# A change to a kernel

A Trainium2 kernel in Tile for eight cores. Each change is traced through the code before it is run; then its result is given, and at the end why.

## The inputs

From the reference program:

~~~python
D_MODEL = 2048
BATCH = 1
SEQ = 512
DEPTH = 1
MEM_LEN = 256
HEAD_DIM = 64
A_WIDTH = 3 * D_MODEL // 8
A_HEADS = A_WIDTH // HEAD_DIM
A_PATTERNS = ((128, 1), (512, 4), (2048, 16))
B_WIDTH = D_MODEL // 4
B_HEADS = B_WIDTH // HEAD_DIM
BLOCK_Q = 128
C_HEADS = 4
C_VW = 3 * D_MODEL // 8
C_DV = C_VW // C_HEADS
C_DK = C_DV // 2
C_KW = C_HEADS * C_DK
C_GATE_RANK = 16
C_GATE_TAU = 16.0
C_CHUNK = 64
MIX_WIDTH = A_WIDTH + B_WIDTH + C_VW
PROJ_SPLITS = (A_WIDTH, A_WIDTH, A_WIDTH, B_WIDTH, B_WIDTH, B_WIDTH, B_HEADS, C_KW, C_KW, C_VW, C_VW, C_GATE_RANK)
PROJ_WIDTH = sum(PROJ_SPLITS)
CROSS_HEADS = 4
CROSS_DH = 128
CROSS_WIDTH = CROSS_HEADS * CROSS_DH
D_FF = ((8 * D_MODEL // 3 + 127) // 128) * 128
CONV_W = 3
REL_BUCKETS = 32
REL_MAX_DIST = 2048
EPS = 1e-6
kernel_name = 'hybrid_dilated_fox_gla_block'
_drawn_inputs = setup_float32
def setup_float32(seed: int = 0) -> dict:
    key = jax.random.key(0)
    ks = jax.random.split(key, 21)
    def nrm(k, shape, scale):
        return jax.random.normal(k, shape, jnp.float32) * scale
    def gain(k, shape):
        return 1.0 + 0.05 * jax.random.normal(k, shape, jnp.float32)
    return {
        'x': nrm(ks[0], (BATCH, SEQ, D_MODEL), 1.0),
        'mem': nrm(ks[1], (BATCH, MEM_LEN, D_MODEL), 1.0),
        'rel_table': nrm(ks[2], (REL_BUCKETS, A_HEADS), 0.5),
        'mem_norm': gain(ks[3], (D_MODEL,)),
        'norm_final': gain(ks[4], (D_MODEL,)),
        'norm_mix': gain(ks[5], (DEPTH, D_MODEL)),
        'w_in': nrm(ks[6], (DEPTH, D_MODEL, PROJ_WIDTH), D_MODEL ** -0.5),
        'f_bias': 3.0 + nrm(ks[7], (DEPTH, B_HEADS), 0.1),
        'c_gate_w2': nrm(ks[8], (DEPTH, C_GATE_RANK, C_KW), C_GATE_RANK ** -0.5),
        'c_gate_b': nrm(ks[9], (DEPTH, C_KW), 0.1),
        'c_norm': gain(ks[10], (DEPTH, C_DV)),
        'w_out': nrm(ks[11], (DEPTH, MIX_WIDTH, D_MODEL), MIX_WIDTH ** -0.5),
        'norm_cross': gain(ks[12], (DEPTH, D_MODEL)),
        'w_cq': nrm(ks[13], (DEPTH, D_MODEL, CROSS_WIDTH), D_MODEL ** -0.5),
        'w_ckv': nrm(ks[14], (DEPTH, D_MODEL, 2 * CROSS_WIDTH), D_MODEL ** -0.5),
        'w_co': nrm(ks[15], (DEPTH, CROSS_WIDTH, D_MODEL), CROSS_WIDTH ** -0.5),
        'norm_ffn': gain(ks[16], (DEPTH, D_MODEL)),
        'w_up': nrm(ks[17], (DEPTH, D_MODEL, 2 * D_FF), D_MODEL ** -0.5),
        'conv_w': nrm(ks[18], (DEPTH, CONV_W, D_FF), CONV_W ** -0.5),
        'conv_b': nrm(ks[19], (DEPTH, D_FF), 0.02),
        'w_down': nrm(ks[20], (DEPTH, D_FF, D_MODEL), D_FF ** -0.5),
    }
def setup_float32(seed=0):
    import zlib
    import numpy as np
    out = dict(_drawn_inputs(seed))
    spreads = {}
    factors = {'mem_norm': 7.73,
     'f_bias': 54.48,
     'c_gate_b': 3.45,
     'c_norm': 2.95,
     'norm_cross': 8.0,
     'conv_b': 36.901,
     'norm_ffn': 8.0}
    for name, (base, spread) in spreads.items():
        noise = np.random.default_rng([zlib.crc32(name.encode()), seed]).standard_normal(out[name].shape)
        drawn = base * np.exp(spread * noise) if base else spread * noise
        out[name] = __import__('jax').numpy.asarray(drawn.astype(out[name].dtype))
    for name, factor in factors.items():
        out[name] = (out[name] * factor).astype(out[name].dtype)
    return out
def setup_inputs():
    return {k: jnp.asarray(v).astype(jnp.bfloat16) for k, v in setup_float32(0).items()}
~~~

## The kernel

This version passes the check below. Parts that the changes do not touch are left out, as marked.

~~~python
import math
import numpy as np
import ml_dtypes
import concourse.bass as bass
from concourse import mybir
G = 2
S, D, KT = 512, 2048, 16
R = S // G
NB = R // 128
NCH = R // 64
RO = R // 8
EPS = 1e-6
# ... lines 13 to 16 left out
BF = mybir.dt.bfloat16
HF = mybir.dt.float16
F32 = mybir.dt.float32
# ... lines 20 to 30 left out
def _bucket(dist):
    d = np.maximum(dist, 1).astype(np.float32)
    large = 16 + (np.log(d / 16) / math.log(2048 / 16) * 16).astype(np.int32)
    return np.where(dist < 16, dist, np.minimum(large, 31)).astype(np.int32)
def _bias_tables():
    t = np.zeros((3, 34, 640), np.float32)
    t[:, 32] = NEG
    for n, top in enumerate((511, 383, 511)):
        for u in range(639):
            d = top - u
            if 0 <= d < S:
                c = int(d <= 128) + int(d % 4 == 0) + int(d % 16 == 0)
                if c:
                    t[n, _bucket(np.array([d]))[0], u] = 1.0
                    hi = np.float32(ml_dtypes.bfloat16(math.log(c)))
# ... lines 46 to 48 left out
class Plan:
    HOP = 0.12
    def __init__(self):
        self.free = {}
        self.flags = {}
        self.slots = {}
        self.ready = 0.0
        self.last = None
        self.queue = []
        self.dma = 0.0
        self.bias = 0.0
    def issue(self, engine, cost, latency=0.0):
        start = max(self.free.get(engine, 0.0), self.ready + (self.HOP if self.last != engine else 0.0))
# ... lines 62 to 69 stand in the diff
            self.dma = max(self.dma, at) + cost
            if f:
                self.flags[f] = self.dma + 2.0
            if f and f == flag:
                break
    def eta(self, flag):
        if flag in self.flags:
            return self.flags[flag]
        t = self.dma
        for at, cost, f in self.queue:
            t = max(t, at) + cost
            if f == flag:
                return t + 2.0
        return None
    def send(self, cost):
        t = self.ready + 0.8
        self.drain(t + 1.0)
        self.dma = max(self.dma, t) + cost
        return self.dma + 1.5
    def add(self, flag, at=None):
        self.flags[flag] = self.ready if at is None else at
    def spawn(self, gen):
        self.threads.append([self.ready, self.last, gen, None, 0.0])
    def run(self, *gens):
        self.threads = threads = [[0.0, None, *(g if isinstance(g, tuple) else (0.0, g))] for g in gens]
        threads[:] = [[t, e, g, None, bias] for t, e, bias, g in threads]
        while threads:
            best = key = None
            for t in threads:
                blocked, at = t[3], t[0]
                if blocked is not None:
# ... lines 101 to 103 left out
                    else:
# ... lines 105 to 107 left out
                        at = max(at, *etas)
                now = self.free.get("PE", 0.0)
                k = ((max(at, now) if t[4] > 0 else at + t[4]), t[4]) if at <= now else (at, t[4])
                if best is None or k < key:
                    best, key = t, k
            assert best is not None, [t[3] for t in threads]
            if isinstance(best[3], tuple):
                for f in best[3]:
                    if f not in self.flags:
                        self.drain(0.0, f)
                best[0] = max([best[0]] + [self.flags[f] for f in best[3]])
            self.ready, self.last, best[3] = best[0], best[1], None
# ... lines 120 to 124 left out
            best[0], best[1] = self.ready, self.last
            if isinstance(r, float):
                best[0] = max(best[0], r)
            elif r is not None:
                best[3] = r
class Engine:
    def __init__(self, real, name, plan):
        self._real, self._name, self._plan = real, name, plan
    def __getattr__(self, op):
# ... lines 134 to 136 left out
        def call(*a, **k):
# ... lines 138 to 143 left out
            if self._name == "PE":
                cost = max(n * 0.52e-3 * (4 if op == "matmul" and k["rhs"].dtype == F32 else 1), 0.03)
            elif self._name == "ACT":
                cost, latency = 0.1 + n * 0.84e-3, 0.12
            elif self._name == "POOL":
                cost = 0.1 + n * 1.1e-3
            else:
                src = k.get("in_", k.get("in0", a[1] if len(a) > 1 else None))
                fast = op in ("tensor_copy", "tensor_scalar") and src.space != bass.MemoryType.PSUM
                cost = 0.07 + n * (0.55e-3 if fast else 1.04e-3)
            self._plan.issue(self._name, cost, latency)
# ... lines 155 to 159 left out
def _kernel(tc, ins, outs):
    nc = tc.nc
    F = Plan()
    pool, sync = nc.gpsimd, nc.sync
    pe, dve, act = Engine(nc.tensor, "PE", F), Engine(nc.vector, "DVE", F), Engine(nc.scalar, "ACT", F)
    gp = Engine(nc.gpsimd, "POOL", F)
# ... lines 166 to 171 stand in the diff
    causal_c = nc.inline_tensor(causal.astype(bf16), name="causal_c")
    triu_c = nc.inline_tensor(np.triu(np.ones((64, 64), np.float32)), name="triu_c")
    sel_np = np.zeros((4, 64, 8), np.float32)
    for m in range(4):
        sel_np[m, :, 2 * m:2 * m + 2] = 1.0
    sel_c = nc.inline_tensor(sel_np, name="sel_c")
# ... lines 178 to 181 left out
    const_guard, cp = enter("const", "left")
    wq_guard, wqp = enter("wq", "left")
    pb_guard, pb = enter("attn", "left")
    pa_guard, p1 = enter("proj", "right")
    psum_guard = tc.psum_pool(name="ps", bufs=1)
    pp = psum_guard.__enter__()
    COUNT = {"big": 3, "att": 3, "gla": 2}
    F.slots = {t: [0.0] * n for t, n in COUNT.items()}
    F.slots.update({t: [0.0] for t in ("cross",)})
    def plain(tag, shape, dt, name):
        return pp.tile(shape, dt, tag=tag, bufs=COUNT[tag], name=name)
    def slot(tag, shape, dt, name):
# ... lines 194 to 197 left out
        if t > F.ready:
            F.ready = t
# ... lines 200 to 209 left out
    def glp(shape, dt=F32, name="gla"):
        return slot("gla", shape, dt, name)
    def give(tag):
        F.slots[tag].append(F.ready)
    def wait(*flags):
        if not all(f in F.flags for f in flags):
            yield flags
        F.ready = max([F.ready] + [F.flags[f] for f in flags])
    def until(t):
        if t > F.ready:
            yield float(t)
# ... lines 221 to 225 left out
    def enter_exchange(stream, outs, sems):
        aps = [t[:] for t in outs]
        with tc.collective(replica_groups=GROUPS, shared_outs=aps, sems=sems, stream=stream) as cc:
            cc.wait_entry_barrier(synchronizes=aps)
        return [cc, list(cc.sems)]
    ALL, EACH = dict(repeat="R p f -> S p R f"), dict(rearrange="R p S f -> S p R f")
    def send(block, cost, *parts):
        cc, slots = block
# ... lines 234 to 238 left out
        return F.send(cost)
    def gather(block, dst, src):
        return send(block, size(dst[:]) * 2 / 0.36e6, (dst, src[:], ALL))
# ... lines 242 to 245 left out
    def copy(e, out, in_, scale=None):
        if e is act:
            act.activation(out, in_, ACTF.Copy, scale=1.0 if scale is None else scale)
        elif scale is None:
            dve.tensor_copy(out, in_)
        else:
            dve.tensor_scalar(out=out, in0=in_, scalar1=scale, scalar2=None, op0=ALU.mult)
    wT = [p1.tile([128, KT, 128], BF, name=f"wT{i}") for i in range(3)]
    wT.append(p1.tile([128, KT, 112], BF, name="wT3"))
    wT.append(p1.tile([128, KT, 97], BF, name="wT4"))
    wRc = p1.tile([128, KT, 192], BF, name="wRc")
    O_QA, O_KA, O_VA, O_QB, O_KB, O_VB, O_F = 0, 768, 1536, 2304, 2816, 3328, 3840
    O_CQ, O_CK, O_CV, O_CR, O_GL = 3848, 4232, 4616, 5384, 6152
    ident = cp.tile([128, 128], HF, name="ident")
    identb = p1.tile([128, 128], BF, name="identb")
    grows = cp.tile([32, 128], BF, name="grows")
    gcols = cp.tile([128, 4, KT], BF, name="gcols")
    gains = {n: gcols[:, i, :] for i, n in enumerate(("norm_mix", "mem_norm", "norm_cross", "norm_ffn"))}
    side_t = wqp.tile([128, 2, D], BF, tag="w_co0", bufs=1, name="side")
# ... lines 265 to 267 left out
    pid = sync.partition_id()
    apid = act.partition_id()
    pair = pid // 2
    for b in range(4):
        e, i = ((sync, pid), (act, apid))[b % 2]
        e.dma_start(out=xo[16 * b:16 * b + 16, :], in_=ins["x"][0, bass.ds(i * 16 + b * 128, 16), :])
    sync.dma_start(out=side[64:96, :], in_=ins["mem"][0, bass.ds(pid * 32, 32), :])
    act.dma_start(out=identb[:], in_=identb_c[:, :])
    act.dma_start(out=gains["norm_mix"], in_=ins["norm_mix"][0].rearrange("(p k) -> p k", k=KT))
    act.preload_act_table_set(TABLE)
    act.dma_start(out=gains["mem_norm"], in_=ins["mem_norm"].rearrange("(p k) -> p k", k=KT))
    for i, n in enumerate(("norm_cross", "norm_ffn")):
# ... lines 280 to 293 stand in the diff
    col(wT[3], 96, 16, slice(O_GL, O_GL + 16), "w3")
    col(wT[4], 0, 96, bass.ds(pair * 96 + O_CK, 96))
    qA = pb.tile([64, S], HF, name="qA")
    kA = pb.tile([128, S], HF, name="kA")
    qH = pb.tile([128, G, R // 2], HF, name="qH")
# ... lines 299 to 301 left out
    Cc = [pb.tile([97, R + 1], F32, name=f"Cc{g}") for g in range(G)]
    states = pb.tile([96, G * NCH + 1, 96], F32, name="states")
    eAB = [pb.tile([128, 8, R], HF, name=f"eAB{g}") for g in range(G)]
    eC = [pb.tile([96, 8, R], HF, name=f"eC{g}") for g in range(G)]
# ... lines 306 to 312 stand in the diff
    a2a = [cp.tile([128, 8, 2 * RO], HF, name=f"a2a{g}") for g in range(G)]
    a_outs = [t[:] for t in (*xg, xm, kvT, *ssaC, *eC, *eAB, *eH, *a2a)]
    a_block = tc.collective(replica_groups=GROUPS, shared_outs=a_outs, sems=32, stream="a")
    acc = a_block.__enter__()
    xa = [acc, list(acc.sems)]
# ... lines 318 to 320 left out
    rel = cp.tile([34, 2], BF, name="rel")
    dve.memset(rel[:], 1.0)
    oh = [pb.tile([34, 640], BF, tag=t, bufs=1, name="oh") for t in ("sg", "osb")]
    fb_b = cp.tile([128, 1], BF, name="fb_b")
    cw2 = cp.tile([16, 96], BF, name="cw2")
    cgb_b = cp.tile([96, 1], BF, name="cgb_b")
    cn_bc = cp.tile([64, 96], BF, name="cn_bc")
    cmask = pb.tile([128, 512], BF, name="cmask")
    triu = cp.tile([64, 64], F32, name="triu")
    sel = cp.tile([64, 8], F32, name="sel")
    with nc.allow_non_contiguous_dma(reason="small vectors"):
        pool.dma_start(out=rel[0:32, 0:1], in_=ins["rel_table"][:, bass.ds(ppid, 1)])
        pool.dma_start(out=rel[0:32, 1:2], in_=ins["rel_table"][:, bass.ds(ppair + 8, 1)])
        pool.dma_start(out=oh[0][:], in_=onehot_c[0, :, :])
        pool.dma_start(out=oh[1][:], in_=onehot_c[bass.ds(phalf + 1, 1), :, :].rearrange("a p r -> (a p) r"))
        pool.dma_start(out=ident[:], in_=ident_c[:, :])
        pool.dma_start(out=cw2[:], in_=ins["c_gate_w2"][0, :, bass.ds(ppair * 96, 96)])
        pool.dma_start(out=cgb_b[:], in_=ins["c_gate_b"][0, bass.ds(ppair * 96, 96)].unsqueeze(1))
        pool.dma_start(out=fb_b[:], in_=ins["f_bias"][0:1, bass.ds(ppid, 1)].to_broadcast([128, 1]))
        pool.dma_start(out=triu[:], in_=triu_c[:, :])
        pool.dma_start(out=cmask[:], in_=causal_c[:, :])
        pool.dma_start(out=cn_bc[:], in_=ins["c_norm"][0:1, bass.ds(phalf * 96, 96)].to_broadcast([64, 96]))
        pool.dma_start(out=sel[:], in_=sel_c[bass.ds(ppair, 1), :, :].rearrange("a p r -> (a p) r"))
    acc.wait_entry_barrier(synchronizes=a_outs)
    a_block.__exit__(None, None, None)
    onesb = cp.tile([128, 128], BF, name="onesb")
    dve.memset(onesb[:], 1.0)
    eps_t = cp.tile([128, 1], F32, name="eps_t")
    dve.memset(eps_t[:], EPS)
    onesf = cp.tile([128, 128], F32, name="onesf")
    dve.memset(onesf[:], 1.0)
    fb = cp.tile([128, 1], F32, name="fb")
    cgb = cp.tile([96, 1], F32, name="cgb")
    toe = [pb.tile([128, 512], F32, name=f"toe{h}") for h in range(2)]
    pidv = dve.partition_id()
    halfv = pidv % 2
    halfa = apid % 2
    w_cq = wqp.tile([128, KT, 512], BF, name="w_cq")
# ... lines 359 to 366 stand in the diff
        col(wRc, 96, 96, bass.ds(pid * 96 + O_CR, 96), "wc", after)
        col(wT[2], 0, 64, bass.ds(pid * 64 + O_QB, 64))
        col(wT[2], 64, 64, bass.ds(pid * 64 + O_KB, 64), "w2")
        for t, o in ((0, O_QA), (1, O_KA)):
            col(wT[t], 0, 64, bass.ds(pid * 64 + o, 64))
            col(wT[t], 64, 64, bass.ds(pair * 64 + (o + 512), 64), f"w{t}")
        yield from wait("toe_out")
        wRa = W["a"] = p1.tile([128, KT, 192], BF, tag="wRa", bufs=1, name="wRa")
        col(wRa, 0, 64, bass.ds(pid * 64 + O_VA, 64))
        col(wRa, 64, 64, bass.ds(pair * 64 + (O_VA + 512), 64))
        col(wRa, 128, 64, bass.ds(pid * 64 + O_VB, 64), "wa")
        bulk_load(wck, ins["w_ckv"][0].rearrange("(p k) c -> p k c", k=KT), 1.56, "wck")
        wout = ins["w_out"][0]
        bulk_load(woH[:], wout[512:768, :].rearrange("(r p) c -> p r c", p=64), 0.4)
        t = pb.tile([128, 2, 8, 256], BF, name="wo")
        bulk_load(t[0:64, 0], wout[0:512, :].rearrange("(r p) c -> p r c", p=64), 0.8)
        bulk_load(t[64:128, 0], wout[768:1280, :].rearrange("(r p) c -> p r c", p=64), 0.8)
        bulk_load(t[0:96, 1], wout[1280:2048, :].rearrange("(r p) c -> p r c", p=96), 1.2, "wo")
        wo["AB"], wo["C"] = t[:, 0], t[0:96, 1]
        yield from wait("sss0")
        for k in range(0, KT, 4):
            if k == CQ:
# ... lines 389 to 394 stand in the diff
            sync.dma_start(out=cws[20 + i:21 + i, 64:112], in_=src[bass.ds(pid * FC + 640, 48)].unsqueeze(0))
    def inv_sqrt(out, ss, n):
        act.activation(out, ss, ACTF.Ln, bias=eps_t[0:out.shape[0], :], scale=1.0 / n)
# ... lines 398 to 400 left out
    xv = [t[:].rearrange("p r (k b f) -> p k b r f", b=NB, f=16) for t in xg]
    def blocks(g):
        yield from wait(f"x{g}")
        for k in range(0, KT, 4):
            for b in range(NB):
                o = xc[g][:, k:k + 4, b, :].rearrange("p k (r f) -> p k r f", f=16)
# ... lines 407 to 412 stand in the diff
        junk2 = pb.tile([96, D // 2], BF, tag="sbuf_s", bufs=3, name="junk2")
        ss = pb.tile([96, 4], F32, name="ss")
        act.activation(junk[:], side[:, 0:D // 2], ACTF.Square, accum_out=ss[:, 0:1])
        dve.tensor_tensor_reduce(out=junk2[:], in0=side[:, D // 2:D], in1=side[:, D // 2:D], scale=1.0, scalar=0.0,
                                 op0=ALU.mult, op1=ALU.add, accum_out=ss[:, 1:2])
# ... lines 418 to 420 left out
        dve.tensor_scalar(out=dg[:, 0, :], in0=identb[0:96, 0:96], scalar1=ss[:, 3:4], scalar2=None, op0=ALU.mult)
        dve.scalar_tensor_tensor(out=dg[:, 1, :], in0=identb[0:96, 0:96], scalar=ss[:, 3:4], in1=dg[:, 0, :],
                                 op0=ALU.mult, op1=ALU.subtract)
        ps = []
        for hk in range(2):
# ... lines 426 to 429 left out
            ps.append(p)
        def out(n, halves, gain):
            t = pb.tile([128, KT, 32], HF, tag="pT", bufs=3, name="xn0")
            w = KT // len(halves)
            dst = (*xg, xm)[n]
            for i, p in enumerate(halves):
                k = slice(i * w, i * w + w)
                dve.tensor_tensor(out=t[:, k, :], in0=p, in1=gains[gain][:, k].unsqueeze(2).to_broadcast([128, w, 32]), op=ALU.mult)
                part = slice(i * w * 32, (i + 1) * w * 32)
                F.add(f"x{n}" if i + 1 == len(halves) else f"x{n}a",
                      send(xa, 2.9 / len(halves), (dst[:, :, part], t[:, k, :].rearrange("p k f -> p (k f)"), ALL)))
# ... lines 441 to 446 stand in the diff
        yield from own_rows()
        gt = yield from glp([128, 32], BF, name="gp")
        pe.transpose(gt[:], grows[:], identb[:32, :32])
        dve.tensor_copy(gcols[:, 2:4, :].rearrange("p g k -> p (g k)"), gt[:])
        give("gla")
# ... lines 452 to 455 left out
                pe.matmul(p[:, k, :], lhsT=sidek[:, k, :], rhs=dg[:, h, 64:96], start=(h == 0), stop=(h == 1))
        yield
# ... lines 458 to 464 stand in the diff
            for c0 in (0, 320):
                ps = yield from glp([1, 320], name="vecp")
                pe.matmul(ps[:], lhsT=rel[:, h:h + 1], rhs=oh[h][:, c0:c0 + 320], start=True, stop=True)
                dve.tensor_copy(vec[:, c0:c0 + 320], ps[:])
                give("gla")
            v = vec
            src = bass.AP(tensor=v.tensor, offset=v.offset + 127, ap=[list(v.ap[0]), [-1, 128], [1, 512]])
            pool.dma_start(out=toe[h][:], in_=src)
            yield
        F.add("toe", F.ready + 6.0)
        F.add("toe_out", 0.0)
# ... lines 476 to 487 left out
    def rproj(b, w, n):
        yield from wait(f"xc{b // NB}")
        yield from wait(f"w{w}")
        ps = yield from big([128, n], name="rp")
        for k in range(KT):
            pe.matmul(ps[:], lhsT=xc[b // NB][:, k, b % NB, :], rhs=W[w][:, k, :], start=(k == 0), stop=(k == KT - 1))
# ... lines 494 to 496 left out
    def proj_cq(g):
        st = sts[g]
        ps = yield from tproj(g, 3, 112)
        def evacuate():
# ... lines 501 to 507 left out
            F.add(f"gate{g}")
# ... lines 509 to 563 left out
    def gates(g):
        st = sts[g]
        yield from wait(f"gate{g}", f"ck{g}", *([f"f{g - 1}"] if g else []))
        gate = yield from glp([96, R], name="gate")
        pe.matmul(gate[:], lhsT=cw2[:], rhs=st["glT"][:], start=True, stop=True)
        yield
        gm = st["gm"]
        ga = pb.tile([97, R], F32, tag="ga", bufs=1, name="ga")
        dve.tensor_scalar(out=gm[0:96, :], in0=gate[:], scalar1=cgb[:], scalar2=None, op0=ALU.add)
        give("gla")
        yield
        act.activation(ga[:], gm[:], ACTF.Abs)
        act.activation(ga[:], ga[:], ACTF.Exp, scale=-1.0)
        act.activation(ga[:], ga[:], ACTF.Ln, bias=1.0)
        yield
        dve.scalar_tensor_tensor(out=gm[:], in0=gm[:], scalar=0.0, in1=ga[:], op0=ALU.min, op1=ALU.subtract)
        C = Cc[g]
        if g:
            dve.tensor_copy(C[:, 0:1], Cc[g - 1][:, R:R + 1])
        dve.tensor_tensor_scan(out=C[:, 1:R + 1], data0=onesf[0:97, 0:1].to_broadcast([97, R]), data1=gm[:],
                               initial=C[:, 0:1], op0=ALU.mult, op1=ALU.add)
        yield
        cs = slice(g * R, g * R + R)
        hi = pb.tile([1, R], HF, tag="chi", bufs=1, name="chi")
        dve.tensor_copy(hi[:], C[96:97, 1:R + 1])
        dve.tensor_copy(kB[64:65, cs], hi[:])
        dve.tensor_tensor(out=kB[96:97, cs], in0=C[96:97, 1:R + 1], in1=kB[64:65, cs], op=ALU.subtract)
        F.add(f"f{g}")
    def gla(g):
# ... lines 593 to 618 left out
        at = yield from glp([64, NCH, 64], name="atp")
# ... lines 620 to 634 left out
        yield from wait(*[f"rc{g * NB + j}" for j in range(NB)])
# ... lines 636 to 645 left out
        gp.tensor_tensor(out=sg[:], in0=sg[:], in1=r, op=ALU.mult)
        gp.tensor_tensor(out=sg[:], in0=sg[:], in1=cn_bc[:].unsqueeze(1).to_broadcast([64, NCH, 96]), op=ALU.mult)
# ... lines 648 to 674 left out
        sent = gather(xa, ssa, ss)
        F.add(f"sss{g}")
        gp.tensor_tensor(out=osb[:], in0=osb[:], in1=sg[:], op=ALU.mult)
# ... lines 678 to 695 left out
    def soft_attn(q, k, nk, bias, vcol, dst, last, flag, pT):
# ... lines 697 to 721 left out
        def values():
# ... lines 723 to 729 left out
            F.add(flag)
# ... lines 731 to 733 left out
    def probs(g, n):
# ... lines 735 to 738 left out
        if not pts:
            pts.append(p1.tile([128, 5, 4, 128], HF, tag="xc0", bufs=1, name="pTs"))
# ... lines 741 to 745 left out
    def attn_b(g, j):
        b = g * NB + j
        yield from wait(f"p2{g}", f"f{g}")
        mix_tiles(g)
        nk = 128 * (b + 1)
        yield from soft_attn(qB[:, b * 128:(b + 1) * 128], kB[:, 0:nk], nk,
                             cmask[:, 384 - 128 * b:384 - 128 * b + nk], 128, mAB[g][64:128, j * 128:(j + 1) * 128], b,
                             f"ab{g}{j}", lambda: probs(g, j))
    def attn_a(g, j):
        b = g * NB + j
        yield from wait(f"p0{g}", f"p1{g}", "toe")
        mix_tiles(g)
        nk = 128 * (b + 1)
        yield from soft_attn(qA[:, b * 128:(b + 1) * 128], kA[0:64, 0:nk], nk,
                             toe[0][:, 384 - 128 * b:384 - 128 * b + nk], 0, mAB[g][0:64, j * 128:(j + 1) * 128], b,
                             f"aa{g}{j}", lambda: probs(g, 2 + j))
    def attn_h(g):
        yield from wait(f"p0{g}", f"p1{g}", "toe")
        mix_tiles(g)
        nk = 256 * (g + 1)
        yield from soft_attn(qH[64:128, g, :], kA[64:128, 0:nk], nk,
                             toe[1][:, 256 - 256 * g:256 - 256 * g + nk], 64, mH[g][:], g * NB + 1,
                             f"ah{g}", lambda: probs(g, 4))
    def chain(*gens):
# ... lines 770 to 776 stand in the diff
        F.add(f"ms{g}")
    Vm = cp.tile([128, 2, 4, 128], HF, name="Vm")
    def memory_kv():
        yield from wait("x2", "wck")
        ps = yield from big([128, 256], name="kvps")
        for k in range(KT):
            pe.matmul(ps[:], lhsT=wck[:, k, :], rhs=xmv[:, k], start=(k == 0), stop=(k == KT - 1))
            if k % 4 == 3:
                yield
        F.add("kvmm")
        def evacuate():
            yield
            kvs = cp.tile([128, 256], HF, name="kvs")
            copy(pick(), kvs[:], ps[:])
            give("big")
            yield from wait("ms0", "msC0")
            F.add("kv", gather(xa, kvT, kvs))
        F.spawn(evacuate())
    xoT = cp.tile([128, KT, 64], BF, name="xoT")
    def own_rows():
        ps = yield from att([128, KT, 64], BF, name="xop")
# ... lines 798 to 802 left out
    def values_mem():
        yield from wait("kv")
        for mb in range(2):
            tp = yield from att([128, 4, 128], HF, name="vtp")
            for h in range(4):
                pe.transpose(tp[:, h, :], kvT[:, 4 + h, mb * 128:(mb + 1) * 128], ident[:])
            yield
            copy(pick(), Vm[:, mb, :, :], tp[:])
            give("att")
            yield
        F.add("Vm")
    xres = [cp.tile([128, KT, RO], F32, name=f"xres{g}") for g in range(G)]
    q4 = cp.tile([128, 4, 160], HF, name="q4")
# ... lines 816 to 862 left out
    def gained(g, gain, tag, bufs=1):
# ... lines 864 to 866 left out
    def cross(g):
# ... lines 868 to 895 left out
        st = cp.tile([128, 4], F32, tag="crst", bufs=1, name="crst")
        dve.tensor_reduce(out=st[:, 0:1], in_=sp[:], op=ALU.max, axis=AX.X, negate=True)
        yield
        p = cp.tile([128, 256], HF, tag="crp", bufs=1, name="crp")
# ... lines 900 to 903 left out
        dve.tensor_scalar(out=p[:], in0=p[:], scalar1=st[:, 2:3], scalar2=None, op0=ALU.mult)
# ... lines 905 to 909 left out
        pT = cp.tile([128, 2, 128], HF, tag="crpT", bufs=1, name="crpT")
# ... lines 911 to 913 left out
        op = yield from att([128, 4, RO], name="crop")
        for h in range(4):
            for mb in range(2):
                pe.matmul(op[:, h, :], lhsT=Vm[:, mb, h, :], rhs=pT[:, mb, h * RO:(h + 1) * RO], start=(mb == 0), stop=(mb == 1))
        yield
        oT = cp.tile([128, 4, RO], HF, tag="croT", bufs=1, name="croT")
# ... lines 920 to 923 left out
        dp_ = yield from att([128, KT, RO], name="codp")
        for c in range(KT):
            for h in range(4):
                pe.matmul(dp_[:, c, :], lhsT=w_co[h // 2][:, h % 2, c * 128:(c + 1) * 128], rhs=oT[:, h, :], start=(h == 0), stop=(h == 3))
# ... lines 928 to 934 left out
        xg = gained(g, "norm_ffn", "xn")
# ... lines 936 to 938 left out
        try:
            next(rb_gen)
        except StopIteration as e:
# ... lines 942 to 948 stand in the diff
            dve.tensor_tensor(out=t[:, k], in0=xg[:, k], in1=rb.unsqueeze(1).to_broadcast([128, w, RO]), op=ALU.mult)
            F.add((f"x2{g}a", f"x2{g}")[i], send(xb[0], 1.45, (ex[g][:, :, i * w * RO:(i + 1) * w * RO],
                                                             t[:, k].rearrange("p k f -> p (k f)"), ALL)))
        give("cross")
    def split_residual(g):
# ... lines 954 to 963 stand in the diff
        n = 5 * i + t if t < 5 else 20 + i
        return cw[:, n:n + 1]
    def taps():
        yield from wait("wcq")
        ps = yield from glp([128, 24], BF, name="cwp")
        pe.transpose(ps[:], cws[:], identb[:24, :24])
        yield
        dve.tensor_copy(cw[:], ps[:])
        give("gla")
        F.add("taps")
    def consts():
        yield from wait("sx1")
        pool.memset(qB[64:97, :], 0.0)
        pool.memset(kB[64:97, :], 0.0)
        pool.memset(qB[64:65, :], -1.0)
        pool.memset(qB[96:97, :], -1.0)
        pool.memset(Cc[0][:, 0:1], 0.0)
        pool.memset(states[:, 0, :], 0.0)
        dve.tensor_copy(fb[:], fb_b[:])
        dve.tensor_copy(cgb[:], cgb_b[:])
        yield
    ORDER = (((proj_cq, None), (proj_ck, None), (proj_rc, 0), (proj_rc, 1), 2, 0, 1, (proj_ra, 0), (proj_ra, 1)),
             ((proj_cq, None), (proj_ck, None), (proj_rc, 0), (proj_rc, 1), 2, 0, 1, (proj_ra, 0), (proj_ra, 1)))
    def project(g):
        for step in ORDER[g]:
            if step in (0, 1, 2):
                yield from proj_a(g, step)
            else:
                proj, b = step
                yield from (proj(g) if b is None else proj(g * NB + b))
        F.add(f"g{g}")
    def out(g, part):
        yield from wait(*((f"mix{g}", f"opc{g}") if part else (f"mixC{g}", "wo", *([f"op{g - 1}"] if g else []))))
        yield from out_proj(g, part)
# ... lines 998 to 1008 stand in the diff
        pe.matmul(warm[:], lhsT=onesb[:], rhs=onesb[:], start=True, stop=True)
    guards = {}
    def load_co():
        nonlocal w_co
        yield from wait("kvmm", "ms0", "msC0")
        w_co = [wqp.tile([128, 2, D], BF, tag=f"w_co{h}", bufs=1, name=f"w_co{h}") for h in range(2)]
# ... lines 1015 to 1052 stand in the diff
        halo = fp.tile([128, 6, 2], F32, name="halo")
        dve.memset(halo[:], 0.0)
        nf_bc = fp.tile([128, 256], BF, name="nf_bc")
        pool.dma_start(out=nf_bc[:], in_=ins["norm_final"][bass.ds(ppid * 256, 256)].unsqueeze(0).to_broadcast([128, 256]))
# ... lines 1057 to 1065 stand in the diff
            if k == KT // 2:
                yield from wait(f"x2{g}")
            pe.matmul(ps, lhsT=w[:, k, :], rhs=x[:, k], start=(k == 0), stop=(k == KT - 1))
            if k % 4 == 3:
                yield
    def ffn_up(g, tiles):
        x = ex[g][:].rearrange("p r (k b f) -> p k b r f", b=NB, f=16)
        for t in tiles:
            yield from wait(f"wu{t // 2}" if t < 5 else "wum")
            if t < 5:
                ps = yield from big([128, 2, R], name="up")
                c = slice(t % 2 * 128, t % 2 * 128 + 128)
                yield from up_mm(g, ps[:, 0, :], wG[t // 2][:, :, c], x)
                yield from up_mm(g, ps[:, 1, :], wV[t // 2][:, :, c], x)
                gate, val = ps[:, 0, :], ps[:, 1, :]
            else:
# ... lines 1082 to 1094 stand in the diff
            dve.tensor_copy(gs[lo:hi, 0:2], halo[lo:hi, t, :])
            act.copy(gs[lo:hi, 2:R + 2], gate)
            yield
            c1 = fp.tile([128, R], F32, tag="c1", bufs=2, name="c1")
            dve.tensor_scalar(out=c1[lo:hi, :], in0=gs[lo:hi, 0:R], scalar1=tap(0, t)[lo:hi],
                              scalar2=tap(3, t)[lo:hi], op0=ALU.mult, op1=ALU.add)
            dve.scalar_tensor_tensor(out=c1[lo:hi, :], in0=gs[lo:hi, 1:R + 1], scalar=tap(1, t)[lo:hi], in1=c1[lo:hi, :],
                                     op0=ALU.mult, op1=ALU.add)
            dve.scalar_tensor_tensor(out=c1[lo:hi, :], in0=gs[lo:hi, 2:R + 2], scalar=tap(2, t)[lo:hi], in1=c1[lo:hi, :],
                                     op0=ALU.mult, op1=ALU.add)
            dve.tensor_copy(halo[lo:hi, t, :], gs[lo:hi, R:R + 2])
            yield
            sl = fp.tile([128, R], F32, tag="sl", bufs=2, name="sl")
            dve.tensor_scalar(out=sl[lo:hi, :], in0=c1[lo:hi, :], scalar1=-40.0, scalar2=None, op0=ALU.max)
            act.activation(sl[lo:hi, :], sl[lo:hi, :], ACTF.Exp, scale=-1.0)
            act.activation(sl[lo:hi, :], sl[lo:hi, :], ACTF.Ln, bias=1.0)
            act.activation(sl[lo:hi, :], sl[lo:hi, :], ACTF.Exp, scale=-1.0)
# ... lines 1112 to 1123 stand in the diff
        yield from until(sent)
        ps = yield from glp([128, NB, 256], HF, name="slabp")
        dv = d[:].rearrange("p r (t b q) -> p t b r q", t=2, b=NB)
        dc = fp.tile([128, 2, NB, 8, 16], HF, tag="slabc", bufs=1, name="slabc")
# ... lines 1128 to 1130 left out
        for t in range(2):
            for b in range(NB):
                pe.transpose(ps[:, b, t * 128:(t + 1) * 128], dc[:, t, b].rearrange("p r q -> p (r q)"), ident[:])
        yield
        s = fp.tile([128, NB, 256], F32, name=f"slab{g}")
        act.copy(s[:], ps[:])
        give("gla")
        slab[g] = s
        F.add(f"slab{g}")
    def ffn_down(g):
        for _ in range(NB):
# ... lines 1142 to 1156 stand in the diff
        F.add(f"down{g}")
    def tail(g, j, ps):
        z = fp.tile([128, 256], F32, tag="fz", bufs=2, name="fz")
        yf = fp.tile([128, 129], F32, tag="y", bufs=2, name="y")
        y = yf[:, 0:128].bitcast(BF)
        junk = fp.tile([128, 256], F32, tag="fjunk", bufs=2, name="fjunk")
# ... lines 1163 to 1165 left out
        dve.tensor_tensor(out=y, in0=z[:], in1=nf_bc[:], op=ALU.mult)
        yield
        ye = yes[g][j]
        yield from until(send(xcx[0], 1.5, (ye, yf[:], ALL)))
        tot = fp.tile([128, 2], F32, tag="ftot", bufs=2, name="ftot")
# ... lines 1171 to 1175 left out
        o = ye[:, :, 0:128].bitcast(BF)
        for r in range(0, 8, 4):
            dve.tensor_scalar(out=o[:, r:r + 3, :], in0=o[:, r:r + 3, :], scalar1=tot[:, 1:2], scalar2=None, op0=ALU.mult)
# ... lines 1179 to 1181 left out
    def run_tails(j):
        for g in range(G):
            yield from wait(f"down{g}{j}")
            yield from tail(g, j, dps[g][j])
    dps = [[], []]
    def residuals():
        yield from wait("x20", "dn")
# ... lines 1189 to 1196 stand in the diff
~~~

## The check

Each version is built for the chip and then run in the instruction-level simulator with its race detector on. The run must end, and the outputs must be finite and agree with the reference within bounds. A version can fail by a data race, a semaphore race, a deadlock, NaN or inf, wrong values, a read of memory that it has not written, or a refusal by the build. The simulator fills memory that was never written with NaN and refuses most reads of bytes that still belong to an earlier tile. Tile gives a tile its slot at its first write; tiles of one tag take their slots in the order in which the code first writes them, while other ready work may be reordered; a deadlock over slots is found when the kernel is built.

## Change 1, to the kernel above

~~~diff
--- before.py
+++ after.py
@@ -62,8 +62,8 @@
         self.free[engine] = start + cost
         self.ready = start + cost + latency
         self.last = engine
-    def load(self, cost, flag=None):
-        self.queue.append((self.ready, cost, flag))
+    def load(self, cost, flag=None, at=None):
+        self.queue.append((self.ready if at is None else at, cost, flag))
     def drain(self, until, flag=None):
         while self.queue and (flag or max(self.dma, self.queue[0][0]) <= until):
             at, cost, f = self.queue.pop(0)
@@ -166,6 +166,7 @@
     bf16 = ml_dtypes.bfloat16
     onehot_c = nc.inline_tensor(_bias_tables(), name="onehot_c")
     eye = np.eye(128, dtype=np.float32)
+    odd_c = nc.inline_tensor(np.repeat(np.eye(2, dtype=np.float32)[:, None], 48, 1), name="odd_c")
     ident_c = nc.inline_tensor(eye.astype(np.float16), name="ident_c")
     identb_c = nc.inline_tensor(eye.astype(bf16), name="identb_c")
     causal = np.where(np.arange(512)[None, :] <= np.arange(128)[:, None] + 384, 0.0, NEG).astype(np.float32)
@@ -280,14 +281,14 @@
         act.dma_start(out=grows[i * KT:(i + 1) * KT, :], in_=ins[n][0].rearrange("(k p) -> k p", p=128))
     F.dma = 4.4
     bulk = []
-    def bulk_load(out, in_, cost=1.56, flag=None, after=None):
+    def bulk_load(out, in_, cost=1.56, flag=None, after=None, at=None):
         i = sync.dma_start(out=out, in_=in_)
         depth = 3 if len(bulk) < 20 else 2
         for dep in ([bulk[-depth]] if len(bulk) >= depth else []) + ([after] if after is not None else []):
             tc.add_manual_dep(i.ins, dep.ins.name, mybir.DependencyInfo(
                 mybir.DependencyClass.Sync, mybir.DependencyReason.DATA), reason="bulk loads")
         bulk.append(i)
-        F.load(cost, flag)
+        F.load(cost, flag, at)
     def col(t, lo, n, src, flag=None, after=None):
         bulk_load(t[:, :, lo:lo + n], w_in[:, :, src], max(0.9, n * 1.46 / 64), flag, after)
     col(wT[3], 0, 96, bass.ds(pair * 96 + O_CQ, 96))
@@ -306,7 +307,7 @@
     eH = [pb.tile([64, 8, R // 2], HF, name=f"eH{g}") for g in range(G)]
     woH = pb.tile([64, 4, 256], BF, name="woH")
     ssaC = [pb.tile([64, 8, NCH], F32, name=f"ssaC{g}") for g in range(G)]
-    xg = [p1.tile([128, 8, KT * RO], HF, name=f"xg{g}") for g in range(G)]
+    xg = [wqp.tile([128, 8, KT * RO], HF, name=f"xg{g}") for g in range(G)]
     xc = [p1.tile([128, KT, NB, 128], HF, tag=f"xc{g}", bufs=1, name=f"xc{g}") for g in range(G)]
     xm = wqp.tile([128, 8, KT * 32], HF, tag="w_co1", bufs=1, name="xm")
     kvT = cp.tile([128, 8, 256], HF, name="kvT")
@@ -359,8 +360,8 @@
     wo, W = {}, {"c": wRc}
     CQ = 8
     def loads():
-        yield from wait("x1")
-        after = xa[0].last_trigger
+        yield from wait("sx1")
+        after = triggers[0]
         with nc.allow_non_contiguous_dma(reason="one gate column"):
             col(wT[4], 96, 1, bass.ds(pid + O_F, 1), "w4", after)
         col(wRc, 0, 96, bass.ds(pid * 96 + O_CV, 96), None, after)
@@ -389,6 +390,7 @@
                 yield from wait("ms0", "msC0")
             bulk_load(w_cq[:, k:k + 4, :], ins["w_cq"][0].rearrange("(k p) c -> p k c", p=128)[:, k:k + 4, :],
                       1.56, "wcq" if k == 12 else None)
+        sync.dma_start(out=odd[:], in_=odd_c[bass.ds(pid % 2, 1), :, :].rearrange("a p r -> (a p) r"))
         for i in range(4):
             src = ins["conv_w"][0, i] if i < 3 else ins["conv_b"][0]
             sync.dma_start(out=cws[5 * i:5 * i + 5, :], in_=src[bass.ds(pid * FC, 640)].rearrange("(t p) -> t p", p=128))
@@ -407,6 +409,7 @@
                 gp.tensor_copy(o, xv[g][:, k:k + 4, b])
             yield
         F.add(f"xc{g}")
+    triggers = []
     def prep():
         yield from until(6.4)
         junk = pb.tile([96, D // 2], BF, tag="sbuf_s", bufs=3, name="junk")
@@ -441,6 +444,7 @@
         for n in range(2):
             out(n, [p[:, :, n * 32:n * 32 + 32] for p in ps], "norm_mix")
             F.add(f"sx{n}")
+            triggers.append(xa[0].last_trigger)
             yield
         give("att")
         give("att")
@@ -458,7 +462,7 @@
         out(2, [p[:]], "mem_norm")
         give("att")
     def toeplitz():
-        yield from wait("x0")
+        yield from wait("gate1")
         vecs = p1.tile([1, 2, 640], F32, tag="wRa", bufs=1, name="vec")
         for h in range(2):
             vec = vecs[:, h, :]
@@ -770,7 +774,7 @@
         for g in gens:
             yield from g
     def attention(g):
-        return [chain(attn_h(g), attn_b(g, 1)), attn_a(g, 0), chain(attn_b(g, 0), attn_a(g, 1))]
+        return [chain(attn_b(g, 1), attn_b(g, 0), attn_h(g)), attn_a(g, 0), attn_a(g, 1)]
     def send_mix(g):
         yield from wait(f"ab{g}0", f"ab{g}1", f"aa{g}0", f"aa{g}1", f"ah{g}")
         F.add(f"mix{g}", send(xa, 1.9, (eAB[g], mAB[g][:], ALL), (eH[g], mH[g][:], ALL)))
@@ -942,7 +946,7 @@
             rb = e.value
         yield
         t = cp.tile([128, KT, RO], HF, tag="x2T", bufs=2, name="x2T")
-        yield from wait("fu")
+        yield from wait("exb")
         w = KT // 2
         for i in range(2):
             k = slice(i * w, i * w + w)
@@ -954,10 +958,11 @@
         h = fp.tile([128, 8, 2 * RO], HF, tag="x2src", bufs=2, name="x2src")
         act.copy(h[:].rearrange("p r (t f) -> p (r t) f", t=2), xres[g][:])
         return x2s[g], exchange(xcx[0], x2s[g], h)
-    ex = {}
+    ex = xg
     xb, xcx, xd, x2s = [None], [None], [None], []
     fpool = [None]
     cws = cp.tile([24, 128], BF, name="cws")
+    odd = cp.tile([48, 2], F32, name="odd")
     cw = cp.tile([128, 24], F32, name="cw")
     dve.memset(cws[:], 0.0)
     def tap(i, t):
@@ -998,11 +1003,11 @@
         F.add(f"op{g}" if part else f"opc{g}")
     def ffn():
         yield from wait("x20a")
-        yield from ffn_up(0, range(6))
+        yield from ffn_up(0, TILES[0])
         yield from wait("x21a")
-        yield from ffn_up(1, range(1))
+        yield from ffn_up(1, TILES[1][:1])
         yield from ffn_down(0)
-        yield from ffn_up(1, range(1, 6))
+        yield from ffn_up(1, TILES[1][1:])
         yield from ffn_down(1)
     warm = plain("big", [128, 128], F32, "warm")
     for _ in range(24):
@@ -1015,38 +1020,47 @@
         for k in range(4):
             bulk_load(w_co[k // 2][:, k % 2, :], ins["w_co"][0].rearrange("(k p) c -> p k c", p=128)[:, k, :],
                       1.56, "wco" if k == 3 else None)
+    def open_ffn():
+        yield from wait("g0", "g1", "xc0", "xc1")
+        xb[0] = enter_exchange("b", ex, 4)
+        F.add("exb")
     def switch_up():
         nonlocal wV, wG, wM
         yield from wait("g0", "g1", "kvmm", "taps", "ab10", "ab11", "aa10", "aa11", "ah1")
         pa_guard.__exit__(None, None, None)
         guards['fu'], fu = enter("ffu", "right", reuse_waits="tile")
-        for g in range(G):
-            ex[g] = fu.tile([128, 8, KT * RO], HF, name=f"ex{g}")
-        xb[0] = enter_exchange("b", [ex[0], ex[1]], 4)
         COLS = ((0, 256), (256, 256), (512, 128))
-        wG, wV = [], []
-        for c, n in COLS:
-            wG.append(fu.tile([128, KT, n], BF, name=f"wG{c}"))
-            wV.append(fu.tile([128, KT, n], BF, name=f"wV{c}"))
-        wM = fu.tile([128, KT, 112], BF, name="wM")
+        wG, wV = [None] * 3, [None] * 3
+        wM = None
+        order = []
+        for w, c in ((wG, 0), (wV, 0), (wG, 2), (wV, 1), (None, 0), (wG, 1), (wV, 2)):
+            order.append(c)
+            if w is None:
+                wM = fu.tile([128, KT, 112], BF, name="wM")
+            else:
+                w[c] = fu.tile([128, KT, COLS[c][1]], BF, name=f"w{len(order)}")
         w_up = ins["w_up"][0].rearrange("(k p) c -> p k c", p=128)
         dve.memset(wM[:, :, 48:64], 0.0)
         for i, (c, n) in enumerate(COLS):
             for w, o in ((wG, FF), (wV, 0)):
                 for k in range(0, KT, 8):
                     bulk_load(w[i][:, k:k + 8, :], w_up[:, k:k + 8, bass.ds(pid * FC + (o + c), n)], 1.56,
-                              f"wu{i}" if w is wV and k else None)
+                              f"wu{i}" if w is wV and k else None, at=F.flags["p11"] + 3.0 if i == 0 else None)
         bulk_load(wM[:, :, 0:48], w_up[:, :, bass.ds(pid * FC + 640, 48)], 1.1)
         bulk_load(wM[:, :, 64:112], w_up[:, :, bass.ds(pid * FC + (FF + 640), 48)], 1.1, "wum")
         F.add("fu")
     def switch_down():
-        nonlocal fp, wD, wDm, halo, nf_bc, ea
+        nonlocal fp, wD, wDm, amm, ep, halo, nf_bc, ea
         yield from wait("op0", "op1", "a2a0", "a2a1", "Vm", "wo")
         pb_guard.__exit__(None, None, None)
         guards['dn'], fp = enter("dn", "left", reuse_waits="tile")
         wD = fp.tile([128, 8, 5, 256], BF, name="wD")
-        wDm = fp.tile([48, 8, 256], BF, name="wDm")
-        ea = [fp.tile([128 if t < 5 else 48, 8, R], BF, name=f"ea{t}") for t in range(6)]
+        wDm = fp.tile([112, 4, 256], BF, name="wDm")
+        dve.memset(wDm[32:64], 0.0)
+        amm = fp.tile([112, R], BF, name="amm")
+        dve.memset(amm[32:64], 0.0)
+        ep = fp.tile([112, 4, R], BF, name="ep")
+        ea = [fp.tile([128 if t < 5 else 112, 8, R], BF, name=f"ea{t}") for t in range(6)]
         x2s.extend(fp.tile([128, 8, 2 * RO], HF, name=f"x2slab{g}") for g in range(G))
         yes.extend([fp.tile([128, 8, 129], F32, name=f"ye{g}{j}") for j in range(NB)] for g in range(G))
         xcx[0] = enter_exchange("c", [*ea, *x2s, *yes[0], *yes[1]], 12)
@@ -1057,9 +1071,10 @@
         wdn = ins["w_down"][0].rearrange("(r q) c -> r q c", q=FC)
         for r in range(8):
             bulk_load(wD[:, r, :, :], wdn[r, 0:640, :].rearrange("(t p) c -> p t c", p=128), 1.0)
-        bulk_load(wDm[:], wdn[:, 640:688, :].rearrange("r p c -> p r c"), 0.6, "wd")
+        for a in range(2):
+            bulk_load(wDm[64 * a:64 * a + 48], wdn[a:8:2, 640:688, :].rearrange("r p c -> p r c"), 0.4, "wd" if a else None)
         F.add("dn")
-    wV = wG = wM = w_co = fp = wD = wDm = halo = nf_bc = ea = None
+    wV = wG = wM = w_co = fp = wD = wDm = amm = ep = halo = nf_bc = ea = None
     yes = []
     def up_mm(g, ps, w, x):
         for k in range(KT):
@@ -1082,13 +1097,15 @@
                 ps = yield from big([112, R], name="upm")
                 yield from up_mm(g, ps[:], wM[:], x)
                 gate, val = ps[64:112, :], ps[0:48, :]
-            post[6 * g + t] = (g, t, gate, val)
+            post[g, t] = gate, val
             F.add(f"up{g}{t}")
+    TILES = ((0, 1, 2, 3, 4, 5), (0, 1, 2, 3, 5, 4))
     post = {}
     def ffn_act(half):
         for n in range(half, 12, 2):
-            yield from wait(f"up{n // 6}{n % 6}", "dn")
-            g, t, gate, val = post[n]
+            g, t = n // 6, TILES[n // 6][n % 6]
+            yield from wait(f"up{g}{t}", "dn")
+            gate, val = post[g, t]
             m, lo = (128, 0) if t < 5 else (48, 64)
             hi = lo + m
             gs = fp.tile([128, R + 2], F32, tag="gs", bufs=2, name="gs")
@@ -1112,12 +1129,23 @@
             yield
             sv = fp.tile([128, R], F32, tag="sv", bufs=2, name="sv")
             dve.tensor_tensor(out=sv[0:m, :], in0=c1[lo:hi, :], in1=sl[lo:hi, :], op=ALU.mult)
-            am = fp.tile([m, R], BF, tag=f"am{m}", bufs=2, name="am")
-            dve.tensor_tensor(out=am[:], in0=val, in1=sv[0:m, :], op=ALU.mult)
+            if t < 5:
+                am = fp.tile([128, R], BF, tag="am", bufs=2, name="am")
+                dve.tensor_tensor(out=am[:], in0=val, in1=sv[0:m, :], op=ALU.mult)
+            else:
+                am = amm
+                for a in range(2):
+                    dve.scalar_tensor_tensor(out=am[64 * a:64 * a + 48, :], in0=val, scalar=odd[0:48, a:a + 1], in1=sv[0:m, :],
+                                             op0=ALU.mult, op1=ALU.mult)
             give("big")
             if g:
                 yield from wait("down0")
-            F.add(f"ea{g}{t}", gather((xcx, xd)[g][0], ea[t], am))
+            sent = gather((xcx, xd)[g][0], ea[t], am)
+            if t == 5:
+                yield from until(sent)
+                pairs = ea[5][:].rearrange("p (m a) f -> p m a f", a=2)
+                gp.tensor_tensor(out=ep[:], in0=pairs[:, :, 0], in1=pairs[:, :, 1], op=ALU.add)
+            F.add(f"ea{g}{t}", None if t == 5 else sent)
     slab = {}
     def residual(g):
         d, sent = split_residual(g)
@@ -1142,15 +1170,17 @@
             t = yield from att([128, 256], name="down")
             dps[g].append(t)
         yield from wait("wd")
-        for t, j in [(t, j) for t in range(3) for j in range(NB)] + [(t, j) for j in range(NB) for t in range(3, 6)]:
+        order = TILES
+        T = order[g]
+        for t, j in [(t, j) for t in T[:3] for j in range(NB)] + [(t, j) for j in range(NB) for t in T[3:]]:
             yield from wait(f"ea{g}{t}")
-            for r in range(8):
-                pe.matmul(dps[g][j][:], lhsT=ea[t][:, r, j * 128:(j + 1) * 128],
+            for r in range(8 if t < 5 else 4):
+                pe.matmul(dps[g][j][:], lhsT=(ea[t] if t < 5 else ep)[:, r, j * 128:(j + 1) * 128],
                           rhs=wD[:, r, t, :] if t < 5 else wDm[:, r, :],
-                          start=(t == 0 and r == 0), stop=(t == 5 and r == 7))
+                          start=(t == 0 and r == 0), stop=(t == order[g][-1] and r == 7 - 4 * (t == 5)))
                 if r % 4 == 3:
                     yield
-            if t == 5:
+            if t == order[g][-1]:
                 F.add(f"down{g}{j}")
         if g == 0:
             xd[0] = enter_exchange("d", ea, 6)
@@ -1189,8 +1219,8 @@
         yield from residual(0)
         yield from wait("x21")
         yield from residual(1)
-    F.run(prep(), consts(), taps(), load_co(), loads(), toeplitz(), blocks(0), blocks(1), project(0), (4.0, project(1)), (2.0, memory_kv()),
-          out(0, 0), out(0, 1), (5.0, out(1, 0)), out(1, 1), (6.0, ffn()), *attention(0), gla(0), send_mix(0), values_mem(), switch_up(), (-20.0, cross(0)), *attention(1), gla(1), gates(0), gates(1),
+    F.run(prep(), consts(), taps(), load_co(), open_ffn(), loads(), toeplitz(), blocks(0), blocks(1), project(0), (4.0, project(1)), (2.0, memory_kv()),
+          out(0, 0), out(0, 1), (5.0, out(1, 0)), out(1, 1), (6.0, ffn()), *attention(0), gla(0), send_mix(0), values_mem(), switch_up(), cross(0), *attention(1), gla(1), gates(0), gates(1),
           send_mix(1), cross(1), switch_down(), ffn_act(0), ffn_act(1), residuals(), run_tails(0), run_tails(1))
     for gd in (guards["dn"], guards["fu"], psum_guard, wq_guard, const_guard):
         gd.__exit__(None, None, None)
~~~

### Trace

1. The diff, in order.
- `Plan.load` and `bulk_load` gain `at`, used only for the planner's queue.
- New DRAM constant `odd_c`.
- `xg` moves from `p1` to `wqp`, and later `ex = xg`.
- `loads` waits `sx1` and takes `triggers[0]`, which `prep` fills. It also loads `odd`.
- `toeplitz` waits `gate1` instead of `x0`.
- The attention chains are reordered.
- `cross` waits `exb`, set by the new `open_ffn`. `switch_up` loses `ex` and orders its tiles anew.
- `TILES` gives g=1 the tile order 0,1,2,3,5,4.
- Tile 5 is packed two cores to one K=112 matmul through `amm`, `ea[5]`, `ep` and `wDm`.
- In `F.run`, `open_ffn()` is added and `cross(0)` loses its bias of -20.

2. Planner `at`. `F.flags["p11"]` must exist when `switch_up` reads it. `switch_up` waits `aa10`, set by `attn_a(1,0)`, and that generator waits `f"p1{g}"`, which is `p11`. The key is present. No instruction changes by this number except in emission order and in the engine that `pick()` chooses.

3. `loads` and `triggers`. In `prep`, trip n=0 adds `sx0` and appends; trip n=1 adds `sx1` and appends with no yield between. When `loads` passes `sx1`, `triggers[0]` is the instruction from n=0. The list is created before `F.run`, so the closure finds it. The dependency only delays weight loads behind an earlier trigger and cannot form a cycle, because the sends do not need those weights.

4. `xg` in `wqp`. Each tile is 8 × 512 × 2 = 8192 bytes per partition, 16 KiB for two. `p1` loses 16 KiB and later `fu` loses 16 KiB (the old `ex`), while `wqp` gains 16 KiB throughout. Both phases balance. In `fp`, `wDm` goes from 4096 to 2048 bytes, the two `am48` buffers (1024) go, and `amm` (512) and `ep` (2048) come: a net fall of 512 bytes. `odd` is 8 bytes before padding.

5. Does exchange b overwrite `xg` while its first contents are being read? The readers are the copies in `blocks(g)` through `xv`, ending in `F.add(f"xc{g}")`, and the matmuls in `tproj`. `open_ffn` waits `g0`, `g1`, `xc0` and `xc1`, so these reads are traced first, and `cc.wait_entry_barrier(synchronizes=aps)` names both buffers. A peer's x2 write follows that barrier. The same form already lets `ea` serve exchanges c and d, and the mechanism does not depend on which pool holds the buffer. In `cross`, `xg = gained(...)` is local, while `ex` is the outer list, so no name collides. `ffn_up` views `ex[g]` in the same `(k b f)` layout that the sends fill.

6. Can `cross` hold its slot and wait on `exb` for ever? `open_ffn` needs `g0`, `g1`, `xc0`, `xc1`, none of which needs `cross`. No cycle.

7. `toeplitz` waits `gate1`. `wRa` loads wait `toe_out`, and `proj_ra` waits `wa`. `gate1` comes from `proj_cq(1)`, the first step of `project(1)`, likely needing `xc1` and `w3` only. `project(0)` blocked on `wa` stands in `rproj` at `wait(f"w{w}")`, before `big(...)`, so it holds no bank. No cycle there.

8. A second question on the delay: `oh[0]` and `oh[1]` sit in the bufs=1 tags `sg` and `osb`, and `gla` writes tiles by those names. If `gla(0)` is traced first, its `sg` write waits for the `toeplitz` matmuls. Those need `rel`, `oh` and a `gla` PSUM slot, of which there are two. `gla(0)` writes `sg` only after `rc0` and `rc1`; the score tile `at` is taken earlier, and its release lies in left-out lines. The matmuls do not read `sg` or `osb`, so a wait alone forms no circle; one would close, for instance, if both PSUM slots were held behind them. The printed lines show no such hold. This stays a residual risk.

9. `switch_up` order. The seven entries cover wG 0,2,1, wV 0,1,2 and `wM` once each; every later subscript finds a tile.

10. Attention order. `send_mix` waits all five flags, whatever the order, and the `probs` indices j, 2+j, 4 are unchanged. It closes.

11. `odd`. `np.repeat` of shape (2,1,2) gives (2,48,2); row pid%2 has a 1 in column pid%2. The load is traced in the same stretch as `cws`, after the `w_cq` loads, before any tile-5 activation. Its 48 rows match `odd[0:48, a:a+1]`, an fp32 [P,1] scalar.

12. `amm` coverage. Rows 32–63 are memset, then rows 0–47 and 64–111 are written: all 112 rows are defined and 48–63 are zero. `wDm` has the same cover from its memset and two loads of [48,4,256]. Tile orders the overlapping rows 32–47. In the `scalar_tensor_tensor`, `val` is the single PSUM tensor input and `sv` and `odd` both start at partition 0. The Trainium skill's Vector page on unwaited instructions concerns two SBUF inputs in different quadrants; these share one.

13. Arithmetic. Core 2m fills rows 0–47 and zeros 64–111; core 2m+1 does the reverse. `ep[:, m] = ea[:, 2m] + ea[:, 2m+1]` places both, adding exact zeros. `wDm[64a:64a+48]` takes `wdn[a:8:2]`, so slot m holds core 2m+a. First trip m=0: cores 0 and 1; last m=3: cores 6 and 7. The sum is on GpSimd with SBUF operands only, which is legal by the Trainium skill's PSUM page.

14. Accumulation. g=0 order ends with t=5, stop at r=7-4=3; g=1 ends with t=4, stop at r=7. Both start at t=0, r=0. Each bank is closed once, after all tiles.

15. Reuse for g=1. `amm`, `ep` and `ea[5]` are single. Tile tracks the gather read, the `gp` read and the matmul reads; exchange d enters after `ffn_down(0)`'s matmuls, with `ea` named in its barrier. `ffn_act` gives `big` back before waiting `down0`, so PE is not starved. Positions n=10 (t=5) and n=11 (t=4) match the `post[g, t]` keys. Send counts per exchange stay the same.

16. Weighing. No certain fault stands. The riskiest new access is exchange b writing over `xg`, closed by the `g0`/`g1` and `xc0`/`xc1` waits with the entry barrier. The late `toeplitz` sharing tags with `gla` is the remaining doubt, a possible deadlock on some schedules. The forecast is a pass.

Verdict before the run: it passes the check (chance of passing: 77 in 100).

### Result

The version passed the check.

## Why change 1 passed

A near version deadlocked:

~~~text
concourse.bass_interp.DeadlockException: Deadlock detected!
Tile wu0_1394 (needed by I-1403, InstDMACopy from kernel.py::285) is waiting for a slot of tag 'wu0' (without tag= or offset=, a tile's tag is its name) of pool 'ffu' (bufs=1); all of that tag's slots are held by wu0_1393.
If the tiles on a line above must be live at the same time, raise bufs= for their tag or give some of them another tag.
Core 0, ins I-1404, InstDMACopy from kernel.py::285 deadlocked waiting for instruction I-1403, InstDMACopy from kernel.py::285 to start in instruction I-1404
[cut]
~~~

From that version to this one:

~~~diff
--- before.py
+++ after.py
@@ -1033,9 +1033,11 @@
         wG, wV = [None] * 3, [None] * 3
         wM = None
+        order = []
         for w, c in ((wG, 0), (wV, 0), (wG, 2), (wV, 1), (None, 0), (wG, 1), (wV, 2)):
+            order.append(c)
             if w is None:
                 wM = fu.tile([128, KT, 112], BF, name="wM")
             else:
-                w[c] = fu.tile([128, KT, COLS[c][1]], BF, name=f"wu{c}")
+                w[c] = fu.tile([128, KT, COLS[c][1]], BF, name=f"w{len(order)}")
         w_up = ins["w_up"][0].rearrange("(k p) c -> p k c", p=128)
         dve.memset(wM[:, :, 48:64], 0.0)
~~~

The easiest place to break was naming in `switch_up`. The rule, stated by the near version's message, is that a tile without `tag=` or `offset=` takes its name as its tag, here with `bufs=1`.

Six of the loop's seven passes make their tile through one call, so only the f-string separates them. `f"wu{c}"` gave both `wG[0]` and `wV[0]` the name `wu0`, and the pairs for columns 1 and 2 collided likewise. These weights are live together: `ffn_up` runs `up_mm` on `wG[t // 2]`, then on `wV[t // 2]`, and tile 1 reads `wG[0]` after tile 0 has read `wV[0]`. The second tile therefore cannot wait for the first to be released. The message shows this: `wu0_1394` waits while `wu0_1393` holds the slot. I-1403 is likely the first load of `wV[0]`, and I-1404 waits behind it. The build found the cycle, so no program existed.

In the passing version `order.append(c)` runs before `name=f"w{len(order)}"`, giving w1, w2, w3, w4, w6 and w7. The fifth pass makes `wM`. All seven tags differ, so no weight tile waits for another's slot within this pool. The matmuls then read the tiles through `wG[c]` and `wV[c]`, whose indices the new names leave alone.

On a chip. No chip run of this version is shown, and a pass in the simulator leaves that open.

The trace in hindsight. The decisive place was step 9, which counted the seven entries and checked that every subscript finds a tile, but did not work out the names or ask whether two shared a tag; the pass was thus reached without closing the risk the near version met. Steps 12 to 14, on the packed tile 5, hold when recounted: rows 32 to 63 are zeroed first, and the stops fall at r=3 and r=7. Step 8 rested on left-out lines of `gla` and the doubt it left open, a slot deadlock from the later `toeplitz`, is settled for the build and simulator by the pass. Step 7's claim that `gate1` needs "`xc1` and `w3` only" is wrong: the left-out `tproj` waits `x1a`, `w3` and `x1` and takes a `big` slot.

To carry over. When a change creates several simultaneously live Tile tiles from one `tile()` call in a loop, expand the name for every trip and check that no two share a tag with too few bufs.
